# A change to a kernel

A Trainium2 kernel in raw Bass. Each change is traced through the code before it is run; then its result is given, and at the end why.

## The inputs

From the reference program:

~~~python
D_MODEL = 1024
BATCH = 1
SEQ = 512
DEPTH = 1
N_MIXERS = 2
N_META = 16
FOX_HEADS = 16
FOX_HEAD_DIM = D_MODEL // FOX_HEADS
FOX_Q_BLOCK = 128
HGRN_EXPAND = 128
HGRN_HEADS = D_MODEL // HGRN_EXPAND
HGRN_DK = HGRN_EXPAND
HGRN_DV = D_MODEL // HGRN_HEADS
HGRN_CHUNK = 64
FFN_HIDDEN = -(-8 * D_MODEL // (3 * 256)) * 256
N_FOX = (DEPTH + N_MIXERS - 1) // N_MIXERS
N_HGRN = DEPTH // N_MIXERS
EPS = 1e-6
GLA_HEADS = 4
GLA_DK = D_MODEL // 2 // GLA_HEADS
GLA_DV = D_MODEL // GLA_HEADS
GLA_GATE_RANK = 16
GLA_GATE_TAU = 16.0
GLA_CHUNK = 64
GLA_IN = 2 * GLA_HEADS * GLA_DK + GLA_HEADS * GLA_DV + GLA_GATE_RANK + GLA_HEADS * GLA_DV
MLA_HEADS = 8
MLA_NOPE = 128
MLA_ROPE = 64
MLA_V = D_MODEL // MLA_HEADS
MLA_Q_LORA = D_MODEL // 4
MLA_KV_LORA = D_MODEL // 8
MLA_IN = MLA_Q_LORA + MLA_KV_LORA + MLA_ROPE
MLA_SCALE = (MLA_NOPE + MLA_ROPE) ** -0.5
ROPE_THETA = 10000.0
Q_BLOCK = 128
MOE_GROUPS = 8
MOE_PER_GROUP = 8
MOE_EXPERTS = MOE_GROUPS * MOE_PER_GROUP
def setup_inputs(seed=0):
    out = dict(first_inputs(seed))
    for name, value in second_inputs(seed + 1).items():
        if name != "x":
            out[name + "_2"] = value
    return out
def setup_inputs(seed=0):
    import zlib
    import numpy as np
    out = dict(_drawn_inputs(seed))
    spreads = {}
    factors = {'attn_norm': 3.454, 'fox_q_norm': 5.936, 'fox_k_norm': 4.235, 'ffn_norm': 4.125}
    for name, (base, spread) in spreads.items():
        noise = np.random.default_rng([zlib.crc32(name.encode()), seed]).standard_normal(out[name].shape)
        drawn = base * np.exp(spread * noise) if base else spread * noise
        out[name] = __import__('jax').numpy.asarray(drawn.astype(out[name].dtype))
    for name, factor in factors.items():
        out[name] = (out[name] * factor).astype(out[name].dtype)
    return out
~~~

## The kernel

This version passes the check below. Parts that the changes do not touch are left out, as marked.

~~~python
from contextlib import ExitStack
import concourse.bass as bass
from concourse import mybir
F32 = mybir.dt.float32
F32R = mybir.dt.float32r
I32 = mybir.dt.int32
U32 = mybir.dt.uint32
ALU = mybir.AluOpType
ACT = mybir.ActivationFunctionType
AX = mybir.AxisListType.X
P = 128
EPS = 1e-6
NEG = -1e30
W_SLOTS = 2
CK_SLOTS = 4
# ... lines 16 to 21 left out
        self.eng, self.sem, self.n = eng, sem, 0
# ... lines 23 to 33 left out
def program(nc, x, meta_tokens, attn_norm, ffn_norm, final_norm, fox_w_in, fox_b_f, fox_q_norm, fox_k_norm,
            fox_w_out, ffn_w_in, ffn_w_out, attn_norm_2, ffn_norm_2, final_norm_2, gla_w_in, gla_w_gate,
            gla_b_gate, gla_out_norm, gla_w_o, moe_w_group, moe_w_expert, moe_w1, moe_w3, moe_w2, out):
    _, SEQ, D = x.shape
    META = meta_tokens.shape[0]
    T = SEQ // P
    KD = D // P
    HEADS = fox_b_f.shape[1]
    HD = D // HEADS
    PAIRS = HEADS // 2
    L = META + SEQ
    FH = ffn_w_out.shape[1]
    FT = FH // P
    GH = 4
# ... lines 48 to 62 left out
    assert (META, HD, GK, GV, KF) == (16, 64, 128, 256, 2) and KD == 8 and T == 4
    c_dram = nc.dram_tensor("c_dram", [HEADS, L], F32)
    with ExitStack() as ctx:
        def sb(name, cols, dt=F32):
            return ctx.enter_context(nc.sbuf_tensor(name, [P, cols], dt))
        def sem(name):
            return ctx.enter_context(nc.semaphore(name))
        ps = ctx.enter_context(nc.psum_tensor("ps", [P, 8 * 512], F32))
        def bank(b, n=1):
            return ps[:, b * 512:(b + n) * 512]
# ... lines 73 to 75 left out
        wring, wsplit = with_halves("wring", W_SLOTS * 4096 + CK_SLOTS * 1024, W_SLOTS * 4096, CK_SLOTS * 1024)
# ... lines 77 to 80 left out
        mkv = sb("mkv", 2 * D)
# ... lines 82 to 91 left out
        ident = sb("ident", P)
# ... lines 93 to 108 left out
        decay, ssg = small(GH * NCH), small(3 * GH * T)
        half = sb("half", 2 * GH)
        alrT = xn_t[:, 0:SEQ]
        reset = xn_t[:, SEQ:2 * SEQ]
        xres = xres_t[:, :].rearrange("p (t d) -> p t d", t=T)
        hT = wring[:, W_SLOTS * 4096:].rearrange("p (k s) -> p k s", k=KD)
        hTh = [hTr[:, k * SEQ:(k + 1) * SEQ] for k in range(KD)]
        xn = xn_t[:, :].rearrange("p (t d) -> p t d", t=T)
        hTm = arena[:, 3584:3584 + KD * META].rearrange("p (k s) -> p k s", k=KD)
        hTm_h, hTm_l = (hTm2[:, i * KD * META:(i + 1) * KD * META].rearrange("p (k s) -> p k s", k=KD) for i in range(2))
        qkvg = big[:, :].rearrange("p (t n) -> p t n", t=T)
        metax = big[0:META, 0:D]
        metan = big[0:META, D:2 * D]
        at = [0]
        def part(n):
            at[0] += n
            return arena[:, at[0] - n:at[0]]
        qa, ka = (part(SEQ).rearrange("p (t d) -> p t d", t=T) for _ in range(2))
        KTm = part(PAIRS * META)
        QT = [part(SEQ) for _ in range(2)]
        KT = [part(L) for _ in range(2)]
        assert at[0] <= 3328
        cT = KT[0][0:HEADS, :]
        tail = W_SLOTS * 4096
        KEYS = [META + P * (i + 1) for i in range(T)]
# ... lines 134 to 145 stand in the diff
        newton = arena[:, 4096:4096 + 9 * HEADS]
        gain_rows = arena[0:NGAIN, 0:P]
        fT = arena[:, 1536:1536 + SEQ]
        early_halves = [(arenar[:, a:a + 512], arenar[:, b:b + 512]) for a, b in ((0, 512), (1152, 2176), (3712, 4224))]
        sg = [arena[:, 0:512], arena[:, 512:1024]]
        prod = [arena[:, 1024:1536], arena[:, 1536:2048]]
        FA = FT // 4 * 2 + 2
        act_h = [bigr[:, f * SEQ:(f + 1) * SEQ] for f in range(FA)]
        act_l = [bigr[:, (FA + f) * SEQ:(FA + f + 1) * SEQ] for f in range(FA)]
        hTl_first = [bigr[:, (k // 2) * 4 * D + 3 * D + (k % 2) * SEQ:(k // 2) * 4 * D + 3 * D + (k % 2 + 1) * SEQ] for k in range(KD)]
        hTl_later = [bigr[:, 12288 + k * SEQ:12288 + (k + 1) * SEQ] for k in range(KD)]
        qT = big[:, 0:2048].rearrange("p (h s) -> p h s", h=GH)
        kT = big[:, 2048:4096].rearrange("p (h s) -> p h s", h=GH)
        gz = big[:, 4096:6144].rearrange("p (h s) -> p h s", h=GH)
        gg = big[:, 6144:8192].rearrange("p (h s) -> p h s", h=GH)
        gv = big[:, 8192:12288].rearrange("p (t n) -> p t n", t=T)
        gr = xn
        qiT, ksT = gz, gg
        kst = mkv[:, :].rearrange("p (h t d) -> p h t d", h=GH, t=T)
        tmp1, D1, D2 = (arena[:, 4096 + 512 * i:4608 + 512 * i] for i in range(3))
        Ex = [arena[:, 2048 + 512 * i:2560 + 512 * i] for i in range(4)]
        atm = arena[:, 0:2048].rearrange("p (h t s) -> p h t s", h=GH, t=T)
        St = arena[:, 4096:6144].rearrange("p (h b v) -> p h b v", h=GH, b=2)
        s_w = [sem(f"weights_in_{i}") for i in range(W_SLOTS)]
        s_wf = sem("forget_weights_in")
# ... lines 171 to 184 left out
        s_gain = sem("gain_columns_ready")
        s_row = sem("gainrow_in")
        s_row2 = sem("later_gainrow_in")
        s_cst = sem("constants_made")
        s_pool = sem("pool_self")
        s_ms = sem("mean_square_ready")
        s_pw = sem("root_taken")
        s_dve = sem("dve_self")
        s_act = sem("act_self")
        s_ss = sem("squares_summed")
        s_xn = sem("normed")
        s_tp = sem("transposed")
        s_tpA = sem("transposed_out_act")
        s_tpD = sem("transposed_out_dve")
        s_mB = sem("proj_done")
        s_eA = sem("proj_out_act")
        s_eD = sem("proj_out_dve")
        s_sqh = sem("head_squares")
        s_rs = sem("head_rstd")
        s_hr = sem("head_roots")
        s_lf = sem("forget_log")
        s_c = sem("decay_ready")
        s_cd = sem("decay_rows_stored")
        s_cb = [[sem(f"decay_rows_in_{i}_{t}") for t in range(T)] for i in range(2)]
# ... lines 209 to 214 stand in the diff
        s_sp = sem("last_keys_read")
        s_mx = sem("row_max_ready")
        s_exp = sem("probs_ready")
        s_pn = sem("probs_normed")
        s_T = sem("probs_transposed")
        s_ptA = sem("probsT_out_act")
        s_pv = sem("pv_done")
        s_prod = sem("attn_out_gated")
        s_ohi = sem("attn_out_high_half")
        s_olo = sem("attn_out_low_half")
        s_mO = sem("outproj_done")
        s_res = sem("residual_added")
        s_mH = sem("gate_up_done")
        s_silu = sem("silu_done")
        s_hid = sem("hidden_ready")
        s_x2 = sem("x2_ready")
        s_yg = sem("row_times_final_norm")
        s_mG = sem("gla_proj_done")
        s_gA = sem("gla_proj_out_act")
        s_gD = sem("gla_proj_out_dve")
        s_er = sem("gla_gate_silu")
        s_gdv = sem("gla_dve_step")
        s_gac = sem("gla_act_step")
        s_gpl = sem("gla_pool_step")
# ... lines 239 to 306 left out
        def add_tile(name, cols, parts, release=None, ends=None, hold=None):
# ... lines 308 to 310 left out
            view = wring[:, slot * 4096:slot * 4096 + k * cols].rearrange("p (k n) -> p k n", k=k)
# ... lines 312 to 326 left out
        unitsB = []
        for name, j in (("k", 0), ("f", 0), ("k", 1), ("q", 0), ("q", 1), ("g", 0), ("g", 1), ("v", 0), ("v", 1)):
            c0 = {"q": 0, "k": D, "v": 2 * D, "g": 3 * D, "f": 4 * D}[name] + j * 512
            if name == "f":
                unitsB += [("f", 0, 0, "D"), ("ft", 0, 0, "D")]
                chunk_at["f0"] = len(chunks)
                chunks.append(("f0", None))
                released.append((s_mB, len(unitsB) - 1))
                tile_at["f0"], tile_ready["f0"] = fweights, (s_wf, 16)
            else:
                if (name, j) in META_EARLY:
                    unitsB.append((name, j, T, "A"))
                unitsB += [(name, j, t, "A" if name == "g" else "AD"[t % 2]) for t in range(T)]
                ends = (s_mB, len(unitsB))
                if (name, j) == ("k", 0):
                    unitsB.append((name, j, T, "A"))
                hold = (s_mB, len(unitsB)) if name in "kv" else None
                if (name, j) == ("v", 1):
                    v1_done, hold = hold, (s_olo, PAIRS)
                add_tile(f"{name}{j}", 512, [(0, KD, 0, W0[:, :, c0:c0 + 512])], ends=ends, hold=hold)
            if (name, j) == ("k", 1):
                unitsB.append(("c", 0, 0, "D"))
            elif (name, j) == ("q", 0):
                unitsB += [("ct", 0, 0, "D"), ("cm", 0, 0, "D")]
        first_of = {v[:2]: u for u, v in reversed(list(enumerate(unitsB)))}
        unit_of = {v[:3]: u for u, v in enumerate(unitsB)}
# ... lines 353 to 395 left out
        rtw = mkv[:, 0:KD * NR].rearrange("p (k n) -> p k n", k=KD)
# ... lines 397 to 412 left out
        def high_half(act, c):
# ... lines 414 to 421 left out
            if c == attn_end:
                act.wait_ge(s_qkt, 2 * PAIRS + 1)
                act.wait_ge(s_S, NS - T)
                act.wait_ge(s_mx, 2 * (NS - T))
            if c == attn_end + len(early_halves):
                act.wait_ge(s_pv, 2 * PAIRS)
                act.wait_ge(s_mx, 2 * NS)
            act.copy(hi, src).then_inc(s_hi, 1)
# ... lines 430 to 454 left out
            return row_part(hTr[:, :], t, i)
        def row_low(t, i):
            return row_part(bigr[:, 12288:12288 + KD * SEQ], t, i)
        def row_bank(t, i):
            return bank(ROW_BANKS[t][i]).rearrange("p (k s) -> p k s", k=4)
        def read_done(h, c):
            if c == 0:
                return h + 1
            if c == NCH - 1:
                return c * GH + h + 1
            return GH + (c - 1) // 2 * 2 * GH + 2 * h + (c - 1) % 2 + 1
        def headbank(h):
            return 1 + h % 2 * 2
        def evacs(units, u):
            return sum(v[3] == units[u][3] for v in units[:u + 1])
        def tile_wait(pe, name):
            s, n = tile_ready[name]
            pe.wait_ge(s, n)
        NS = PAIRS * T
        OB, QB = 6, 7
        def sbank(s, e, a, b):
            if a >= 512:
                return bank((s % 2) * 2 + e)[:, a - 112:b - 112]
            return bank((1 - s % 2) * 2 + e)[:, a:b]
# ... lines 479 to 485 stand in the diff
            return s_ptA, 2 * s + e + 1
        block = ctx.enter_context(nc.Block())
        at13 = [big[:, 0:4096], big[:, 6144:10240], wring[:, 0:4096], wring[:, 4096:8192], big[:, 12288:16384], hT_t[:, :]]
        at2 = [big[:, 4096:6144], big[:, 10240:12288], wring[:, tail:tail + 2048], wring[:, tail + 2048:tail + 4096], mkv[:, :]]
        def w13_slot(i):
            return at13[i].rearrange("p (g k n) -> p g k n", g=2, k=KD)
        def w2_slot(i):
            return at2[i].rearrange("p (k n) -> p k n", k=KF)
        W1 = moe_w1[0].rearrange("e (p k) n -> e p (k n)", k=KD)
        W3 = moe_w3[0].rearrange("e (p k) n -> e p (k n)", k=KD)
        WW2 = moe_w2[0].rearrange("e (p k) n -> e p (k n)", k=KF)
        BUNCHES = EXPERTS // BUNCH
        R = BUNCH * C
        assert R == P and EXPERTS % BUNCH == 0
        HG, YG = P // 2, D // 4
        msg = [arena[:, i * HG:(i + 1) * HG] for i in range(2)]
        mhid = [arena[:, 128 + i * HG:128 + (i + 1) * HG] for i in range(2)]
        mhT = [arena[:, 256 + i * 64:256 + i * 64 + KF * C] for i in range(2)]
        place = arena[:, 384:384 + R]
        val, gate2, gate_more, vrel, vover, gates = (arena[:, 512 + i * 2 * T:512 + (i + 1) * 2 * T] for i in range(6))
        gatecol = arena[:, 560:560 + BUNCHES + 1]
        placecol, gate_tmp, first_here = (arena[:, 578 + i:579 + i] for i in range(3))
        Y, Yhi, Ylo = arena[:, 640:640 + D], arenar[:, 1664:1664 + D], arenar[:, 2688:2688 + D]
        xeT = arena[:, 3712:3712 + KD * R].rearrange("p (k r) -> p k r", k=KD)
# ... lines 510 to 553 left out
        ohp = arena[:, 640 + T * NR + 3 * T * EXPERTS:640 + T * NR + 5 * T * EXPERTS].rearrange("p (a n) -> p a n", a=2 * T)
        ovm = arena[:, 1664:1664 + SPILL * EXPERTS].rearrange("p (i n) -> p i n", n=EXPERTS)
        gi_u = sb("gi_u", 8 * T, U32)
        ei_u = sb("ei_u", 8 * T, U32)
        ovf_i = sb("ovf_i", SPILL + 1, I32)
        @block.sync
        def _(sp):
            for t in range(T):
                sp.dma_start(xres[:, t, :], x[0, t * P:(t + 1) * P, :]).then_inc(s_x[t], 16)
            def decay_rows(p, i):
                if p >= 2:
                    sp.wait_ge(s_mx, 2 * (T * (p - 2) + i + 1))
                rows = c_dram[2 * p:2 * p + 2, 0:KEYS[i]].unsqueeze(0).to_broadcast([P, 2, KEYS[i]])
                sp.dma_start(cb[p % 2][i], rows).then_inc(s_cb[p % 2][i], 16)
            for w, (slot, dmas, release) in enumerate(tiles):
                name = tile_names[w]
                if name == "g1":
                    sp.wait_ge(s_eD, evacs(unitsB, first_of["cm", 0]))
                    sp.dma_start(c_dram[:, :], cT).then_inc(s_cd, 16)
                elif name == "wo0":
                    sp.wait_ge(s_mB, first_of["f", 0] + 1)
                    sp.dma_start(gainrow[:, :], final_norm.rearrange("(a n) -> a n", a=1).to_broadcast([P, D])).then_inc(s_row, 16)
                    sp.wait_ge(s_cd, 16)
                    sp.wait_ge(s_hr, 3)
                    for i in range(T):
# ... lines 579 to 584 stand in the diff
                        decay_rows(s // T, s % T)
                if w >= W_SLOTS:
                    sp.wait_ge(*tiles[w - W_SLOTS][2])
                for dst, src in dmas:
                    if w == 0:
                        for k in range(0, KD, 4):
                            sp.dma_start(dst[:, k:k + 4, :], src[:, k:k + 4, :]).then_inc(s_w[slot] if k else s_first, 16)
                    else:
                        sp.dma_start(dst, src).then_inc(s_w[slot], 16)
                if w == 0:
                    sp.dma_start(fweights, W0[:, :, 4 * D + HEADS - C:4 * D + HEADS]).then_inc(s_wf, 16)
                if w == W_SLOTS - 1:
                    sp.dma_start(bf[:, :], fox_b_f.to_broadcast([P, HEADS])).then_inc(s_small, 16)
                    sp.dma_start(outn[:, :], gla_out_norm.to_broadcast([P, GV])).then_inc(s_small, 16)
                    sp.wait_ge(s_wz, 1)
                    for g in range(4):
                        sp.dma_start(wgate[g * C:g * C + RANK, :], gla_w_gate[0]).then_inc(s_small, 16)
            def gate_up_in(e, j, last=None):
                w13 = w13_slot(j)
                if last is not None:
                    sp.wait_ge(s_gu, last)
                for g, src in enumerate((W1, W3)):
                    sp.dma_start(w13[:, g, :, :].rearrange("p k n -> p (k n)"), src[e]).then_inc(s_e13[j], 16)
            def down_in(e, j, last=None):
                if last is not None:
# ... lines 610 to 651 left out
        def _(act):
# ... lines 653 to 659 left out
            for i, v in enumerate((fox_q_norm, fox_k_norm)):
                for e in range(2):
                    act.dma_start(gain_rows[rows + i:rows + i + 1, e * HD:(e + 1) * HD], v).then_inc(s_gin, 16)
# ... lines 663 to 676 left out
                    act.activation(hTh[k], bank(k), ACT.Copy,
                                   scale=gain[:, k:k + 1] if gain is not None else 1.0).then_inc(s_tpA, 1)
            def high_halves(first, end, before):
                for c in range(first, end):
                    before(c)
                    high_half(act, c)
            act.wait_ge(s_meta, 16)
            squares(0, T, metax, META)
            for t in range(T):
                act.wait_ge(s_x[t], 16)
                squares(0, t, xres[:, t, :])
            high_halves(0, 2, lambda c: None)
            act.wait_ge(s_gain, 2)
            tp_out(0, gcols[:, 0:KD])
            def headsq(n, src, rows=P):
                if n >= 2:
                    act.wait_ge(s_rs, n - 1)
                act.activation(scr[n % 2][0:rows, :], src, ACT.Square).then_inc(s_sqh, 1)
            def proj_out(tile):
                for u, (name, j, t, eng) in enumerate(unitsB):
                    if eng == "A" and (name, j) == tile:
                        act.wait_ge(s_mB, u + 1)
                        if name == "g":
                            act.activation(gateT[j * T + t], bank(u % 8), ACT.Sigmoid).then_inc(s_eA, 1)
                            continue
# ... lines 702 to 708 stand in the diff
            g_at = chunk_at["g0"]
            def before_chunk(c):
                for tile in (("k", 0), ("k", 1), ("q", 0), ("q", 1), ("g", 0), ("g", 1), ("v", 0)):
                    if chunk_at[f"{tile[0]}{tile[1]}"] + KD - 1 + CK_SLOTS == c:
                        proj_out(tile)
                if c == chunk_at["k1"] + KD - 1:
                    act.wait_ge(s_lf, 1)
                    act.activation(zt[:, :], zt[:, :], ACT.Exp).then_inc(s_lf, 1)
                    act.wait_ge(s_lf, 2)
                    act.activation(zt[:, :], zt[:, :], ACT.Ln, bias=1.0).then_inc(s_lf, 1)
                n = c - (g_at + CK_SLOTS)
                if n == 0:
                    act.wait_ge(s_eA, evacs(unitsB, first_of["q", 1] + 2))
                    act.wait_ge(s_eD, evacs(unitsB, first_of["q", 1] + 3))
                if 0 <= n < 2 * T:
                    headsq(n, qkvg[:, n % T, n // T * D:(n // T + 1) * D])
                elif n == 2 * T:
                    headsq(n, mkv[0:META, 0:D], META)
                if c == chunk_at["g1"] + KD - 1:
                    act.wait_ge(s_rs, 10)
                    act.activation(rsq[:, :], ssq[:, :], ACT.Ln).then_inc(s_hr, 1)
                    act.wait_ge(s_hr, 1)
                    act.activation(rsq[:, :], rsq[:, :], ACT.Exp, scale=-0.5).then_inc(s_hr, 1)
            high_halves(CK_SLOTS, attn_end, before_chunk)
            act.wait_ge(s_small, 16 * 6)
# ... lines 734 to 736 left out
            act.activation(KTm, bank(3)[:, 0:PAIRS * META], ACT.Copy, scale=kgain).then_inc(s_qkA, 1)
            def qk_out(p, i):
                act.wait_ge(s_qkt, 2 * p + i + 2)
                if p >= 2:
                    act.wait_ge(s_S, T * (p - 1))
                src = bank(QB if p else 1 + i)
                if i == 0:
                    act.activation(QT[p % 2], src, ACT.Copy, scale=qgain).then_inc(s_qkA, 1)
                else:
                    if p == 0:
                        act.wait_ge(s_qkA, 2)
                    act.copy(KT[p % 2][:, 0:META], KTm[:, p * META:(p + 1) * META])
                    act.activation(KT[p % 2][:, META:L], src, ACT.Copy, scale=kgain).then_inc(s_qkA, 1)
            def exps(s):
                n = META + P * (s % T + 1)
                for e in range(2):
                    act.wait_ge(s_mx, 2 * s + e + 1)
                    v = Pb[s % 3][e][:, 0:n]
                    act.activation(v, v, ACT.Exp, scale=-1.0, bias=mxn[:, 2 * s + e:2 * s + e + 1],
                                   accum_out=rsum[:, 2 * s + e:2 * s + e + 1]).then_inc(s_exp, 1)
            def pt_out(s):
                i = s % T
                q = slice(i % 2 * P, (i % 2 + 1) * P)
                if i % 2 == 0:
                    wait(act, s_pv, 2 * (s // T - 1) + i // 2 + 1)
                if s == 2:
                    act.wait_ge(s_stage, 4)
# ... lines 764 to 770 stand in the diff
                act.wait_ge(s_prod, p + 1)
                act.copy(hTh[p], prod_o).then_inc(s_ohi, 1)
            qk_out(0, 0)
            act.wait_ge(s_cd, 16)
            qk_out(0, 1)
            proj_out(("v", 1))
            exps(0)
            for s in range(NS):
                p, i = divmod(s, T)
                if s + 1 < NS:
                    exps(s + 1)
                if i == 2 and p:
                    out_high(p - 1)
                pt_out(s)
                if i < 2 and p + 1 < PAIRS:
                    qk_out(p + 1, i)
                if p == PAIRS - 1 and i == 0:
                    high_half(act, attn_end)
                if p == PAIRS - 1 and i == 2:
                    high_half(act, attn_end + 1)
                    high_half(act, attn_end + 2)
            out_high(PAIRS - 1)
            def norm(n, done):
                for t in range(T):
                    act.wait_ge(*done(t))
# ... lines 796 to 840 left out
            def before_gla(c):
# ... lines 842 to 849 left out
                for h, (j, k) in enumerate(HEAD_AT):
                    if c == chunk_at[f"gr{j}"] - ffn_end + k + CK_SLOTS:
                        act.wait_ge(s_gU, 2 * h + 1)
                        act.copy(kst[:, h, :, :], bank(headbank(h)).rearrange("p (t d) -> p t d", t=T)).then_inc(s_kst, 1)
# ... lines 854 to 861 left out
            def rows_out(t):
                for i in range(2):
                    act.wait_ge(s_rt, 2 * t + i + 1)
                    act.copy(row_high(t, i), row_bank(t, i)).then_inc(s_rtA, 1)
# ... lines 866 to 880 left out
            def turned_out(t):
                if t == 3:
                    act.wait_ge(s_lg, 2)
                for i in range(2):
                    act.wait_ge(s_tt, 2 * t + i + 1)
                    act.copy(tile_turned(t)[:, 4 * i:4 * i + 4, :], bank(TURN_BANKS[t % 2][i]).rearrange("p (k s) -> p k s", k=4)).then_inc(s_tc, 1)
# ... lines 887 to 900 left out
            act.copy(cnt, bank(LOGIT_BANKS[1])[:, 2 * EXPERTS:3 * EXPERTS]).then_inc(s_cntc, 1)
            def tokens_out(g, n):
                act.wait_ge(s_G, g * 2 + n + 1)
                act.copy(G[:, n * 512:(n + 1) * 512], bank(n)).then_inc(s_Ge, 1)
            def xT_out(g, i, b):
                act.wait_ge(s_xTp, g * 2 + i + 1)
                act.copy(xeT[:, 4 * i:4 * i + 4, :].rearrange("p k r -> p (k r)"), bank(b)).then_inc(s_xT, 1)
            def placesT_out(g, i, b):
                act.wait_ge(s_ST, g + 1)
                act.copy(S4[i], bank(b)).then_inc(s_S4, 1)
# ... lines 911 to 915 left out
            def y_out(b, j, rows):
                act.wait_ge(s_my, b + 1)
                for n in range(2):
                    last = act.copy(rows[:, n * YG:(n + 1) * YG], bank(6 + j % 2)[n * C:(n + 1) * C, 0:YG])
# ... lines 920 to 1002 left out
        def _(pe):
            def transposes(n, ready, added=0):
                if added:
                    pe.wait_ge(s_res, added)
                for t in range(T):
                    pe.wait_ge(*ready(t))
                    for k in range(KD):
                        last = pe.transpose(bank(k)[:, t * P:(t + 1) * P], xn[:, t, k * P:(k + 1) * P], ident[:, :])
# ... lines 1011 to 1026 left out
            pe.transpose(bank(6)[:, 0:NGAIN], gain_rows, ident[0:NGAIN, 0:NGAIN]).then_inc(s_gT, 1)
            pe.wait_ge(s_xn, 1)
            for k in range(KD):
                last = pe.transpose(bank(7)[:, k * META:(k + 1) * META], metan[:, k * P:(k + 1) * P], ident[0:META, 0:META])
# ... lines 1031 to 1033 left out
            def free(units, u, sA, sD):
                if u >= 8:
                    v = u - 8
                    pe.wait_ge(sA if units[v][3] == "A" else sD, evacs(units, v))
# ... lines 1038 to 1068 left out
            def meta_rows(name, j):
                u = unit_of[name, j, T]
                free(unitsB, u, s_eA, s_eD)
                for k in range(KD):
                    for g in range(4):
                        last = pe.matmul(bank(u % 8)[32 * g:32 * g + META, 0:P], hTm[:, k, :], tile_at[f"{name}{j}"][:, k, g * P:(g + 1) * P],
                                         start=(k == 0), stop=(k == KD - 1), skip_group_check=True)
                last.then_inc(s_mB, 1)
            def forget_by_head():
# ... lines 1078 to 1080 left out
                free(unitsB, u, s_eA, s_eD)
                free(unitsB, u + 1, s_eA, s_eD)
# ... lines 1083 to 1086 left out
            def in_groups(o, w, hTl):
                for a in range(0, KD, 4):
                    for n, half in enumerate((hTl, hTh)):
                        for g in range(4):
                            last = pe.matmul(o[g * C:(g + 1) * C, :], w[:, a + g, :], half[a + g].bitcast(F32), start=(a == 0 and n == 0),
                                             stop=(a == 4 and n == 1), skip_group_check=True)
                return last
            def forget_by_token():
                u = first_of["ft", 0]
                pe.wait_ge(s_eD, evacs(unitsB, u - 1))
# ... lines 1097 to 1100 left out
            def cumulated():
                pe.wait_ge(s_lf, 4)
                u = first_of["c", 0]
                free(unitsB, u, s_eA, s_eD)
# ... lines 1105 to 1114 left out
            def decay_rows():
                u = first_of["ct", 0]
                pe.wait_ge(s_c, 1)
                free(unitsB, u, s_eA, s_eD)
                for t in range(T):
                    last = pe.transpose(bank(u % 8)[0:HEADS, t * P:(t + 1) * P], ncc[:, t * HEADS:(t + 1) * HEADS], ident[:, :])
                last.then_inc(s_mB, 1)
                free(unitsB, u + 1, s_eA, s_eD)
                pe.transpose(bank((u + 1) % 8)[0:HEADS, 0:META], ncc[0:META, T * HEADS:(T + 1) * HEADS],
                             ident[0:META, 0:META]).then_inc(s_mB, 1)
            def meta_keys():
                pe.wait_ge(s_kam, 1)
                pe.wait_ge(s_eA, evacs(unitsB, unit_of["v", 0, T - 2]))
                pe.wait_ge(s_eD, evacs(unitsB, unit_of["v", 0, T - 1]))
                for p in range(PAIRS):
                    last = pe.transpose(bank(3)[:, p * META:(p + 1) * META], mkv[0:META, p * P:(p + 1) * P], ident[0:META, 0:META])
                last.then_inc(s_qkt, 1)
            def qk(p, i):
# ... lines 1133 to 1137 left out
                b = bank(QB if p else 1 + i)
                for t in range(T):
                    last = pe.transpose(b[:, t * P:(t + 1) * P], (qa, ka)[i][:, t, :], ident[:, :])
                last.then_inc(s_qkt, 1)
            def scores(s):
                p, i = divmod(s, T)
                n = META + P * (i + 1)
                if i == 0:
                    pe.wait_ge(s_qkA, 2 * p + 3)
                if s >= 2:
                    pe.wait_ge(s_mx, 2 * (s - 1))
                if i == 0 and p:
                    pe.wait_ge(s_sp, p)
                mid = [0, n - P * ((i + 1) // 2), min(n, 512)] if i else [0, n]
                todo = [(s, a, b) for a, b in zip(mid, mid[1:])] + ([(s + 1, 512, L)] if i == T - 2 else [])
                for r, a, b in todo:
                    for e in range(2):
                        d = slice(e * HD, (e + 1) * HD)
                        last = pe.matmul(sbank(r, e, a, b), QT[p % 2][d, r % T * P:(r % T + 1) * P], KT[p % 2][d, a:b], start=True, stop=True)
                last.then_inc(s_S, 1)
            def ptrans(s):
                i = s % T
                for e in range(2):
                    pe.wait_ge(s_pn, 2 * s + e + 1)
                    if s:
                        pe.wait_ge(*probsT_out(s - 1, e))
                    v = Pb[s % 3][e]
                    for j in range(i + 1):
                        last = pe.transpose(ptbank(e)[:, P * j:P * (j + 1)], v[:, META + P * j:META + P * (j + 1)], ident[:, :])
# ... lines 1167 to 1190 stand in the diff
                    cumulated()
                elif name == "ct":
                    decay_rows()
                elif name == "f":
                    forget_by_head()
                else:
                    project(unitsB, (name, j) == ("k", 0), name, j, 0, hTl_first, name != "g", s_eA, s_eD, s_mB)
                    if (name, j) == ("k", 0):
                        meta_rows(name, j)
            def banks_free(units, sA, sD):
                pe.wait_ge(sA, sum(v[3] == "A" for v in units))
                pe.wait_ge(sD, sum(v[3] == "D" for v in units))
            def early_sums(k):
                w = chunk("wo0", k)
                if k == 0:
                    pe.wait_ge(s_mx, 2 * NS)
                pe.wait_ge(s_olo, k + 1)
                for t in range(T):
                    last = three(bank(t), cut((hTh[k], hTl_first[k]), t * P, (t + 1) * P), w, k == 0, False)
                last.then_inc(s_ck, 1)
            pe.wait_ge(s_qkA, 3)
            scores(0)
            banks_free(unitsB, s_eA, s_eD)
            scores(1)
            for s in range(NS):
# ... lines 1216 to 1223 left out
                if i < 2 and p + 1 < PAIRS:
# ... lines 1225 to 1227 left out
            pv(PAIRS - 1, 1)
# ... lines 1229 to 1257 left out
            def attn_banks():
                pe.wait_ge(*probsT_out(NS - 1, 1))
                pe.wait_ge(s_prod, PAIRS)
# ... lines 1261 to 1263 left out
            def rows_turned(t):
# ... lines 1265 to 1269 left out
                for i in range(2):
                    for q in range(4):
                        k = 4 * i + q
                        last = pe.transpose(bank(ROW_BANKS[t][i])[:, q * P:(q + 1) * P], xn[:, t, k * P:(k + 1) * P], ident[:, :])
# ... lines 1274 to 1353 left out
            def head_units(h):
# ... lines 1355 to 1360 left out
                for t in range(T):
                    last = pe.transpose(bank(headbank(h))[:, t * P:(t + 1) * P], ksT[:, h, t * P:(t + 1) * P], ident[:, :])
# ... lines 1363 to 1367 left out
            for j in range(2):
                for k in range(KD):
                    w = chunk(f"gr{j}", k)
                    for t in range(T):
                        if k == 0 and j == 0:
                            pe.wait_ge(s_gD, evacs(unitsG, max(u for u, v in enumerate(unitsG) if v[:3] == ("v", 0, t))))
# ... lines 1374 to 1391 left out
            def in_tile(t):
                for h in range(GH):
                    if t >= 2:
                        pe.wait_ge(s_go, (t - 2) * GH + (h | 1) + 1)
                    last = pe.matmul(obank(h, t), atm[:, h, t, :], gv[:, t, h * GV:(h + 1) * GV], start=(h % 2 == 0), stop=False,
                                     skip_group_check=True)
                    if t == 0:
                        last.then_inc(s_in, 1)
            def from_states(cs):
                for h in range(GH):
                    for c in cs:
                        rows = slice(c % 2 * CH, (c % 2 + 1) * CH)
                        pe.wait_ge(s_S2, (c - 1) * GH + h + 1)
                        pe.matmul(obank(h, c // 2)[rows, :], qiT[:, h, c * CH:(c + 1) * CH], St[:, h, c % 2, :],
                                  start=False, stop=(c % 2 == 1), skip_group_check=True).then_inc(s_in, 1)
# ... lines 1407 to 1420 left out
            def turned(t):
                pe.wait_ge(s_res, 28 + t + 1)
                for i in range(2):
                    wait(pe, s_tc, 2 * (t - 2) + i + 1)
                    for q in range(4):
                        k = 4 * i + q
                        last = pe.transpose(bank(TURN_BANKS[t % 2][i])[:, q * P:(q + 1) * P], xres[:, t, k * P:(k + 1) * P], ident[:, :])
# ... lines 1428 to 1442 left out
            def added_up(p, parts):
                for i, (m, v, at) in enumerate(parts):
                    n = v.shape[1]
                    last = pe.matmul(bank(LOGIT_BANKS[p])[:, at * EXPERTS:(at + n) * EXPERTS].rearrange("p (t n) -> p t n", t=n), m[:, :], v,
                                     start=(i == 0 and at == 0), stop=(i == len(parts) - 1), skip_group_check=True)
# ... lines 1448 to 1467 left out
            def xT(g, i, b):
                pe.wait_ge(s_Ge, g * 2 + 2)
                v = G.rearrange("p (m k) -> p k m", k=KD)
                for k in range(4):
                    last = pe.transpose(bank(b)[:, k * R:(k + 1) * R], v[:, 4 * i + k, :], ident[:, :])
                last.then_inc(s_xTp, 1)
            def placesT(g, b):
                for t in range(T):
                    last = pe.transpose(bank(b)[:, t * P:(t + 1) * P], one_hots(g)[1][:, t, :], ident[:, :])
                last.then_inc(s_ST, 1)
            def gate_up(j, slot, r, ready):
                w13 = w13_slot(slot)
                o = bank(2 + j % 2)
                for k in range(KD):
# ... lines 1482 to 1484 left out
                    for i in range(4):
                        last = pe.matmul(o[i * C:(i + 1) * C, 0:2 * HG], xeT[:, k, r * C:(r + 1) * C], w[:, :, i // 2, :, i % 2],
                                         start=(k == 0), stop=(k == KD - 1), skip_group_check=True)
# ... lines 1488 to 1492 left out
            def hidden(j):
                for i in range(2):
                    r = slice(i * HG, (i + 1) * HG)
                    last = pe.matmul(bank(4)[r, 0:HG], mhid[j % 2], ident[:, r], start=True, stop=True, skip_group_check=True)
# ... lines 1497 to 1501 left out
            def down(j, slot):
                w2 = w2_slot(slot)
                for k in range(KF):
                    for n in range(4):
                        last = pe.matmul(bank(6 + j % 2)[n * C:(n + 1) * C, 0:YG], mhT[j % 2][:, k * C:(k + 1) * C], w2[:, k, n * YG:(n + 1) * YG],
                                         start=(k == 0), stop=(k == KF - 1), skip_group_check=True)
# ... lines 1508 to 1656 left out
            pe.wait_ge(s_myD, EXPERTS)
            for i in range(8):
                t, n = divmod(i, 2)
                wait(pe, s_add, 8 * (BUNCHES - 1) + i - 1)
                pe.matmul(bank(n), gated_places[:, t * P:(t + 1) * P], Y[:, n * 512:(n + 1) * 512], start=True, stop=True).then_inc(s_cm, 1)
        @block.vector
        def _(dve):
            me = Count(dve, s_dve)
            roots = Count(dve, s_ms)
            def rms_scale(dst, src, n):
                roots.inc(dve.tensor_scalar(dst, src, 1.0 / n, EPS, ALU.mult, ALU.add))
                dve.wait_ge(s_pw, roots.n)
            def tp_out(n, gain):
                for k in range(KD):
                    dve.wait_ge(s_tpA, KD * n + k + 1)
                    lo = (hTl_later if n else hTl_first)[k]
                    if gain is not None:
                        dve.scalar_tensor_tensor(out=lo, in0=bank(k), scalar=gain[:, k:k + 1], in1=hTh[k], op0=ALU.mult,
                                                 op1=ALU.subtract).then_inc(s_tpD, 1)
                    else:
                        dve.tensor_tensor(lo, bank(k), hTh[k], ALU.subtract).then_inc(s_tpD, 1)
            def normed_tile(t, n_ss):
                dve.wait_ge(s_ss, n_ss)
                rms_scale(rstd[:, t:t + 1], ss[:, t:t + 1], D)
                dve.tensor_scalar(xn[:, t, :], xres[:, t, :], rstd[:, t:t + 1], None, ALU.mult).then_inc(s_xn, 1)
# ... lines 1682 to 1687 stand in the diff
            def root_of_tile(t):
                dve.wait_ge(s_ss, t + 2)
                root_of(rstd[:, t:t + 1], ss[:, t:t + 1])
            def scaled_tile(t):
                dve.wait_ge(s_pw, t + 2)
                dve.tensor_scalar(xn[:, t, :], xres[:, t, :], rstd[:, t:t + 1], None, ALU.mult).then_inc(s_xn, 1)
            dve.wait_ge(s_ss, 1)
            root_of(rstd[0:META, T:T + 1], ss[0:META, T:T + 1])
            root_of_tile(0)
            dve.wait_ge(s_pw, 1)
            dve.tensor_scalar(metan, metax, rstd[0:META, T:T + 1], None, ALU.mult).then_inc(s_xn, 1)
            root_of_tile(1)
            scaled_tile(0)
            dve.wait_ge(s_gT, 1)
            dve.tensor_copy(gcol[:, :], bank(6)[:, 0:NGAIN]).then_inc(s_gain, 1)
            dve.wait_ge(s_tp, 1)
            dve.wait_ge(s_gain, 1)
            dve.tensor_tensor(hTm, bank(7)[:, 0:KD * META].rearrange("p (k s) -> p k s", k=KD),
                              gcols[:, 0:KD].unsqueeze(2).to_broadcast([P, KD, META]), ALU.mult).then_inc(s_tpD, 1)
            root_of_tile(2)
            scaled_tile(1)
            root_of_tile(3)
            scaled_tile(2)
            dve.tensor_scalar(qgain, qgain, float(HD) ** -0.5, None, ALU.mult).then_inc(s_gain, 1)
            scaled_tile(3)
# ... lines 1713 to 1718 left out
            dve.tensor_reduce(sel[:, :], ident[:, :].rearrange("p (g n) -> p n g", g=4)[:, C - H:C, :], AX, ALU.add).then_inc(s_sel, 1)
            for u, (name, j, t, eng) in enumerate(unitsB):
# ... lines 1721 to 1726 left out
                elif name == "ft":
# ... lines 1728 to 1731 left out
                    dve.wait_ge(s_eD, evacs(unitsB, u))
# ... lines 1733 to 1735 left out
                elif name == "c":
# ... lines 1737 to 1740 left out
                    dve.wait_ge(s_eD, evacs(unitsB, u))
                    dve.tensor_scalar(ncc[:, :], cc[:, :], -1.0, None, ALU.mult).then_inc(s_c, 1)
                elif name == "ct":
                    dve.wait_ge(s_c, 1)
                    dve.tensor_copy(cT[:, META:L], b[0:H, :]).then_inc(s_eD, 1)
                elif name == "cm":
                    dve.tensor_copy(cT[:, 0:META], b[0:H, 0:META]).then_inc(s_eD, 1)
                else:
                    o = {"q": 0, "k": D, "v": 2 * D}[name] + j * 512
                    dve.tensor_copy(qkvg[:, t, o:o + 512], b).then_inc(s_eD, 1)
                if (name, j, t) == ("q", 1, T - 1):
# ... lines 1752 to 1757 left out
                    dve.tensor_scalar(ssq[:, :], ssq[:, :], 1.0 / HD, EPS, ALU.mult, ALU.add).then_inc(s_rs, 1)
# ... lines 1759 to 1764 left out
            def rowmax(s):
# ... lines 1766 to 1772 left out
                for m, (a, b) in enumerate(cuts):
                    for e in range(2):
# ... lines 1775 to 1778 left out
                        ins = dve.tensor_tensor_reduce(out=Pb[s % 3][e][:, a:b], in0=sbank(s, e, a, b), in1=bias, scale=-1.0,
# ... lines 1780 to 1791 left out
            def normed_probs(s):
# ... lines 1793 to 1795 left out
                for e in range(2):
                    v = Pb[s % 3][e][:, 0:n]
                    dve.tensor_scalar(v, v, rinv[:, 2 * s + e:2 * s + e + 1], None, ALU.mult).then_inc(s_pn, 1)
            def gated(p):
# ... lines 1800 to 1802 left out
                dve.tensor_tensor(prod_o, bank(OB), gateT[p], ALU.mult).then_inc(s_prod, 1)
# ... lines 1804 to 1811 left out
            gated(PAIRS - 1)
# ... lines 1813 to 1916 left out
            dve.wait_ge(s_gA, evacs(unitsG, zl))
# ... lines 1918 to 2240 left out
        def _(pool):
            me = Count(pool, s_pool)
            me.inc(pool.memset(ident[:, :], 0.0))
# ... lines 2244 to 2248 left out
            me.inc(pool.memset(half[:, :], -0.5))
            me.wait()
            one_row = [[1, P]]
            me.inc(pool.affine_select(out=ident[:, :], in_=ident[:, :], compare_op=ALU.not_equal, fill=1.0, base=0,
# ... lines 2253 to 2266 left out
            def root(v):
                pool.wait_ge(s_ms, rooted.n + 1)
                rooted.inc(pool.tensor_tensor(v, v, half[0:v.shape[0], 0:v.shape[1]], ALU.pow))
# ... lines 2270 to 2281 left out
            def stage(p, i):
                if p:
                    pool.wait_ge(s_qkt, 2 * (p - 1) + i + 2)
                for t in range(T):
                    src = qkvg[:, t, i * D + p * P:i * D + (p + 1) * P].rearrange("p (e d) -> p e d", e=2)
                    last = pool.tensor_tensor((qa, ka)[i][:, t, :].rearrange("p (e d) -> p e d", e=2), src,
                                              (rq, rk_)[i][:, t, 2 * p:2 * p + 2].unsqueeze(2).to_broadcast([P, 2, HD]), ALU.mult)
# ... lines 2289 to 2304 left out
            mk = mkv[0:META, 0:D].rearrange("p (h d) -> p h d", h=H)
            pool.tensor_tensor(mk, mk, rsq[0:META, 8 * H:9 * H].unsqueeze(2).to_broadcast([META, H, HD]), ALU.mult).then_inc(s_kam, 1)
            low_halves(c + 6, attn_end)
            masked_rows(0)
            for p in range(PAIRS):
                if p + 1 < PAIRS:
# ... lines 2311 to 2313 left out
                if p == PAIRS - 1:
# ... lines 2315 to 2318 left out
            out_low(PAIRS - 1)
# ... lines 2320 to 2333 left out
            for h in range(GH):
                low_halves(ends[h - 1] if h else ffn_end + CK_SLOTS, ends[h])
                if h == 0:
                    pool.wait_ge(s_x2, T)
                    pool.dma_start(gainrow[:, :], ffn_norm_2.to_broadcast([P, D])).then_inc(s_row2, 16)
                    pool.wait_ge(s_gD, evacs(unitsG, kl))
# ... lines 2340 to 2389 left out
~~~

## The check

Each version is built for the chip and then run in the instruction-level simulator with its race detector on. The run must end, and the outputs must be finite and agree with the reference within bounds. A version can fail by a data race, a semaphore race, a deadlock, NaN or inf, wrong values, a read of memory that it has not written, or a refusal by the build. The simulator fills memory that was never written with NaN and refuses most reads of bytes that still belong to an earlier tile.

## Change 1, to the kernel above

~~~diff
--- before.py
+++ after.py
@@ -134,12 +134,16 @@
         CB = sum(KEYS)
         cbs = [arena[:, 3328:3328 + 2 * CB], wring[:, tail:tail + 2 * CB]]
         cb = [[v[:, 2 * sum(KEYS[i + 1:]):2 * sum(KEYS[i:])].rearrange("p (e s) -> p e s", e=2) for i in range(T)] for v in cbs]
-        Pb = [[wring[:, 4096 + (2 * i + e) * L:4096 + (2 * i + e + 1) * L] for e in range(2)] for i in range(3)]
+        Pb2 = [wring[:, 4096 + 2 * i * L:4096 + 2 * (i + 1) * L] for i in range(3)]
+        Pb = [[v.rearrange("p (s e) -> p s e", e=2)[:, :, e] for e in range(2)] for v in Pb2]
         prod_o = wring[:, 4096 + 6 * L:4096 + 6 * L + SEQ]
         at_pt = tail + 2 * CB
         PT_first = [wring[:, at_pt + e * SEQ:at_pt + (e + 1) * SEQ].rearrange("p (j q) -> p j q", j=2) for e in range(2)]
         PT_last = [qkvg[:, :, e * D:e * D + 2 * P] for e in range(2)]
-        PTm = [mkv[0:META, i * 4 * P:(i + 1) * 4 * P].rearrange("p (e q) -> p e q", e=2) for i in range(2)]
+        PTm = [mkv[0:2 * META, i * 2 * P:(i + 1) * 2 * P] for i in range(2)]
+        mv = mkv[0:2 * META, D:2 * D]
+        mv_of = [mv.rearrange("(s e) (p f d) -> s e p f d", e=2, f=2, p=PAIRS)[:, e, :, e, :] for e in range(2)]
+        mv_in = mkv[64:64 + META, D:2 * D].rearrange("s (p e d) -> s p e d", p=PAIRS, e=2)
         assert at_pt + 2 * SEQ <= W_SLOTS * 4096 + CK_SLOTS * 1024 and 3328 + 2 * CB <= 6144
         gateT = [xn_t[:, p * SEQ:(p + 1) * SEQ] for p in range(PAIRS)]
         scr = [arena[:, 4096:5120], arena[:, 5120:6144]]
@@ -209,6 +213,8 @@
         s_cbm = sem("decay_rows_masked")
         s_stage = sem("pair_staged")
         s_kam = sem("meta_keys_normed")
+        s_mvz = sem("meta_values_zeroed")
+        s_mvo = sem("meta_values_by_head")
         s_qkt = sem("pair_transposed")
         s_qkA = sem("pair_qT_kT_ready")
         s_S = sem("scores_ready")
@@ -479,7 +485,7 @@
         def ptbank(e):
             return bank(4 + e)
         def ptmbank(i):
-            return bank(QB)[0:META, P:3 * P] if i >= 2 else ptbank(1)[0:META, 2 * P:4 * P]
+            return bank(QB)[0:2 * META, P:2 * P] if i >= 2 else ptbank(1)[0:2 * META, 2 * P:3 * P]
         def turned_probs(i, e):
             return (PT_first, PT_last)[i // 2][e]
         def probsT_out(s, e):
@@ -579,6 +585,10 @@
                         if i == T - 1:
                             sp.wait_ge(s_mB, unit_of["v", 1, T] + 1)
                         decay_rows(0, i)
+                    sp.wait_ge(s_eA, evacs(unitsB, unit_of["v", 1, T]))
+                    sp.wait_ge(s_mvz, 1)
+                    for e in range(2):
+                        sp.dma_start(mv_of[e], mv_in[:, :, e, :]).then_inc(s_mvo, 16)
                 elif name == "wo1":
                     sp.wait_ge(*v1_done)
                     for s in range(T, NS):
@@ -702,7 +712,8 @@
                         o = {"q": 0, "k": D, "v": 2 * D}[name] + j * 512
                         if t == T:
                             for g in range(4):
-                                last = act.copy(mkv[0:META, o - D + g * P:o - D + (g + 1) * P], bank(u % 8)[32 * g:32 * g + META, 0:P])
+                                r = 0 if name == "k" else 64
+                                last = act.copy(mkv[r:r + META, o - D + g * P:o - D + (g + 1) * P], bank(u % 8)[32 * g:32 * g + META, 0:P])
                             last.then_inc(s_eA, 1)
                         else:
                             act.copy(qkvg[:, t, o:o + 512], bank(u % 8)).then_inc(s_eA, 1)
@@ -764,7 +775,7 @@
                 for e in range(2):
                     act.wait_ge(s_T, 2 * s + e + 1)
                     if e:
-                        act.copy(PTm[i // 2][:, :, q], ptmbank(i).rearrange("p (e q) -> p e q", e=2))
+                        act.copy(PTm[i // 2][:, q], ptmbank(i))
                     act.copy(turned_probs(i, e)[:, 0:i + 1, q],
                              ptbank(e)[:, 0:P * (i + 1)].rearrange("p (j q) -> p j q", j=i + 1)).then_inc(s_ptA, 1)
             def out_high(p):
@@ -1167,24 +1178,23 @@
                     if e:
                         if i == 2:
                             pe.wait_ge(s_qkA, min(2 * p + 5, 2 * PAIRS + 1))
-                        for f in range(2):
-                            last = pe.transpose(ptmbank(i)[:, f * P:(f + 1) * P], Pb[s % 3][f][:, 0:META], ident[:, :])
+                        last = pe.transpose(ptmbank(i), Pb2[s % 3][:, 0:2 * META], ident[:, :])
                     last.then_inc(s_T, 1)
             def pv(p, half):
                 i = 2 * half + 1
                 pe.wait_ge(*probsT_out(p * T + i, 1))
                 if half == 0 and p:
                     pe.wait_ge(s_prod, p)
-                for j in range(-1, i + 1):
+                if (p, half) == (0, 0):
+                    pe.wait_ge(s_mvo, 32)
+                pe.matmul(bank(OB)[:, (i - 1) * P:(i + 1) * P], mv[:, p * P:(p + 1) * P], PTm[half], start=True, stop=False,
+                          skip_group_check=True)
+                for j in range(i + 1):
                     for e in range(2):
                         h = 2 * p + e
                         o = bank(OB)[e * HD:(e + 1) * HD, (i - 1 if j < i else i) * P:(i + 1) * P]
-                        if j < 0:
-                            last = pe.matmul(o, mkv[0:META, D + h * HD:D + (h + 1) * HD], PTm[half][:, e, :], start=True, stop=False,
-                                             skip_group_check=True)
-                        else:
-                            last = pe.matmul(o, qkvg[:, j, 2 * D + h * HD:2 * D + (h + 1) * HD], turned_probs(i, e)[:, j, 0 if j < i else P:2 * P],
-                                             start=False, stop=(j == i), skip_group_check=True)
+                        last = pe.matmul(o, qkvg[:, j, 2 * D + h * HD:2 * D + (h + 1) * HD], turned_probs(i, e)[:, j, 0 if j < i else P:2 * P],
+                                         start=False, stop=(j == i), skip_group_check=True)
                 last.then_inc(s_pv, 1)
             for name, j in (("k", 0), ("f", 0), ("k", 1), ("c", 0), ("q", 0), ("ct", 0), ("q", 1), ("g", 0), ("g", 1), ("v", 0), ("v", 1)):
                 if name == "c":
@@ -1682,6 +1692,7 @@
             dve.memset(gain_rows, 1.0).then_inc(s_gz, 1)
             dve.memset(zf[:, :], 0.0).then_inc(s_gz, 1)
             dve.memset(wgate[:, :], 0.0).then_inc(s_wz, 1)
+            dve.memset(mv, 0.0).then_inc(s_mvz, 1)
             me.link(dve.memset(ssq[:, :], 1.0))
             def root_of(v, mean):
                 roots.inc(dve.tensor_scalar(v, mean, 1.0 / D, EPS, ALU.mult, ALU.add))
~~~

### Trace

1. Hunks in diff order.
 - Views: `Pb2[i]` is `wring` columns 4096+2iL to 4096+2(i+1)L. `Pb[i][e]` becomes its stride-2 half. `PTm[i]` becomes `mkv[0:32, 256i:256i+256]`. New are `mv`, `mv_of` and `mv_in` on `mkv`.
 - Semaphores: `s_mvz`, `s_mvo`.
 - `ptmbank`: 32 rows by 128 columns in bank 5 or bank 7.
 - SP: two waits and two DMAs at the end of the "wo0" branch.
 - ACT: the meta copy goes to row 64 for v. The `PTm` copy is 2-D.
 - PE: one meta transpose per s, and one meta matmul per `pv`, which waits on `s_mvo`.
 - DVE: memset of `mv`.

2. Does the interleaved `Pb` keep its footprint? L = 16+512 = 528. Three slots of 1056 columns fill 4096 to 7264, and `prod_o` starts at 4096+6L = 7264. The total is unchanged. `Pb[i][e][:, a:b]` is [128, b-a] with step 2. Rowmax writes it, `exps` rewrites it in place, and `normed_probs` scales it. All are fp32 operands whose dim 0 steps one row, so each is legal. Closed by the view arithmetic.

3. Can the two heads of a slot now collide? Head e owns columns 2k+e, so ACT on one head and DVE or PE on the other touch different words. The ranges interleave but share no byte. Each printed operation addresses only its own head, except the meta transpose. That transpose reads both heads and stands under `if e:`, after `pe.wait_ge(s_pn, 2 * s + e + 1)` with e=1, so the count is 2s+2 and both heads are scaled.

4. What does the meta transpose give? `Pb2[s % 3][:, 0:2 * META]` is [128, 32], column 2k+e being meta key k of head e. The result is [32, 128], row 2k+e, matching `ptmbank`. For i<2 it lies in bank 5 columns 256:384, while the other transposes fill columns 0 to at most 256. For i>=2 it lies in bank 7 columns 128:256, behind the existing `s_qkA` wait at i==2. For s=3 the rewrite follows `probsT_out(2, 1)`, i.e. `s_ptA` at 6. That increment is on the ACT copy after the `PTm` copy, and ACT is a strict FIFO. The bank is drained first.

5. Does `PTm` hold all that the matmul reads? i=0 writes columns 0:128 of `PTm[0]`, i=1 writes 128:256; i=2 and i=3 do the same for `PTm[1]`. Every write covers rows 0 to 31. `pv(p, half)` waits for `s_ptA` of s = 4p+2·half+1, e=1, which the ACT stream reaches after both copies. Reuse is held by `wait(act, s_pv, 2 * (s // T - 1) + i // 2 + 1)`: for s=4 that is `s_pv` at 1, so `pv(0,0)` has finished. The first write overlays the meta keys in rows 0:16. `meta_keys` transposed those before ACT made `KTm`, earlier in ACT's stream. No early overwrite remains.

6. Who writes `mv`? DVE zeroes `mkv[0:32, 1024:2048]` and raises `s_mvz`. ACT puts v meta rows in `mkv[64:80, 1024:2048]`, from o-D = 1024+512j. The keys still go to rows 0:16, columns 0:1024. SP then waits for `s_mvz` at 1 and for `s_eA` at the count of unit ("v",1,T). Are both v tiles included? ACT runs `proj_out` in unit order and v0 precedes v1, so the count covers both. The last of four copies carries the increment, and ACT completes in queue order.

7. Are the DMA views right? `mv_of[e]` has row 2s+e and columns 128p+64e+d, shape [16, 8, 64]. `mv_in[:, :, e, :]` has row 64+s and columns 128p+64e+d, same shape. The destination's partition movement is entirely in dim 0, with a step of two rows; later dims stay within the row. The Trainium skill warns that a DMA mis-addresses when a non-leading dim steps partitions, which neither side does. The one-row step requirement is worded for compute engines; for a DMA's leading dim the skill does not state it. Source rows 64 to 79 and destination rows 0 to 31 are disjoint, as are the two destinations. Both DMAs end before `s_mvo` reaches 32, and PE waits for exactly 32, so an intermediate count cannot release it.

8. Does the new SP wait close a cycle? SP must see ACT run `proj_out(("v", 1))`, which follows `qk_out(0, 0)`, the `s_cd` wait and `qk_out(0, 1)`. `s_cd` comes from the store issued at "g1". `qk_out` needs PE transposes of Pool's staged q and k, from tiles loaded earlier. The first things SP holds back are the wo0 load and the pair-1 decay rows. The first printed consumers of wo0 are `high_half(act, attn_end)`, when p is the last pair, and the early sums. The pair-0 decay rows are issued before the wait. On PE, `banks_free` precedes `scores(1)`, so all v evacuations are finished before the first `pv`. The chain runs one way.

9. Is the matmul equal to the removed one? `mv[:, p*128:(p+1)*128]` is [32,128] and `PTm[half]` [32,256], giving [128,256]. Output row 64e+d sums v(k, head 2p+e, d) times row 2k+e; rows of the other head multiply zeros. Memset zeros times finite probabilities add nothing. K = 32 on both operands, both starting at partition 0. The output of 256 fp32 is within one bank.

10. Does `start=True` over all four quadrants lose anything? The skill says the first matmul of a group clears the bits of the whole bank in the quadrants written. For half 0 it comes before every j matmul of both heads, and it sets the bits of columns 0:256. Those then accumulate with `start=False`. For half 1, columns 256:512 are set, and half 0's data stays although its bits go; its sums were already complete. For p>0, `s_prod` at p protects the bank from overwriting before the gate reads it.

11. Removed waits and later users: the old meta loop carried no waits of its own. Later views of `mkv` (`rtw`, `kst`, the last of `at2`) have partly omitted guards. Their old guard already had to follow PE's meta reads. The DMA reads of rows 64 to 79 precede those PE reads through `s_mvo`. Omitted early lines could touch `mkv`, but no printed one writes its right half before the memset.

12. No step yields a failure. The riskiest new access is PE's read of `mv`, assembled by memset, ACT copy and two partition-strided DMAs. `pe.wait_ge(s_mvo, 32)`, behind SP's waits on `s_eA` and `s_mvz`, orders it. Remaining doubt is the builder's treatment of the two-row partition step and the omitted lines. The forecast is a pass.

Verdict before the run: it passes the check (chance of passing: 83 in 100).

### Result

The version was refused by the build.

~~~text
AssertionError: Cannot rearrange SBTensorHandle or PSumTensorHandle across different partitions
  line 2398, in kernel: program(nc, *args)
  line 145, in program: mv_of = [mv.rearrange("(s e) (p f d) -> s e p f d", e=2, f=2, p=PAIRS)[:, e, :, e, :] for e in range(2)]
~~~

## Why change 1 failed

Another version passed the same check. Against the failing version:

~~~diff
--- before.py
+++ after.py
@@ -142,7 +142,7 @@
         PT_last = [qkvg[:, :, e * D:e * D + 2 * P] for e in range(2)]
         PTm = [mkv[0:2 * META, i * 2 * P:(i + 1) * 2 * P] for i in range(2)]
         mv = mkv[0:2 * META, D:2 * D]
-        mv_of = [mv.rearrange("(s e) (p f d) -> s e p f d", e=2, f=2, p=PAIRS)[:, e, :, e, :] for e in range(2)]
+        mv_of = [mkv[e:2 * META:2, D:2 * D].rearrange("s (p f d) -> s p f d", p=PAIRS, f=2)[:, :, e, :] for e in range(2)]
         mv_in = mkv[64:64 + META, D:2 * D].rearrange("s (p e d) -> s p e d", p=PAIRS, e=2)
         assert at_pt + 2 * SEQ <= W_SLOTS * 4096 + CK_SLOTS * 1024 and 3328 + 2 * CB <= 6144
         gateT = [xn_t[:, p * SEQ:(p + 1) * SEQ] for p in range(PAIRS)]
~~~

The build stops in `program` while it makes the views, before the engine blocks that use them. The blamed line is `mv_of = [mv.rearrange("(s e) (p f d) -> s e p f d", e=2, f=2, p=PAIRS)[:, e, :, e, :] for e in range(2)]`. Here `mv = mkv[0:2 * META, D:2 * D]` is an SBUF view of 32 partitions by 1024 columns. The pattern `(s e)` splits its leading dim, 32 partitions, into s = 16 and e = 2, so e becomes a second dim that steps one partition. The builder refuses this in `rearrange`: "Cannot rearrange SBTensorHandle or PSumTensorHandle across different partitions". The index `[:, e, :, e, :]`, which would leave partitions in dim 0 alone, comes only after the refused call.

The repair selects the partitions by a slice, `mkv[e:2 * META:2, D:2 * D]`, and then rearranges only the columns with `"s (p f d) -> s p f d"`. The selected elements are the same: rows e, e+2, up to 30+e, and columns 128p+64e+d. It therefore cures the refusal without changing what the DMAs move.

The deciding rule comes from the message. The SBUF page agrees for compute operands, which take partitions from dim 0 alone, and the DMA page warns of SBUF patterns whose later dims step partitions.

On a chip. The build refuses this version, so no program exists and nothing reaches a chip.

The trace in hindsight. Step 7 went wrong. It described the final shape: "The destination's partition movement is entirely in dim 0, with a step of two rows; later dims stay within the row." That holds after indexing, but the five-dim view that `rearrange` must first return was not examined. Written out, `(s e)` over `mkv[0:32]` gives dim 0 a step of two partitions and dim 1 a step of one partition. Dim 1 is exactly what the DMA page warns about, and the step cited that warning while testing only the indexed result. The other new views in the hunk split columns only, as `mv_in` does with `"s (p e d) -> s p e d"`, so the odd one out was visible in print.

Step 12's "No step yields a failure" and its forecast of a pass were therefore false. It placed part of its remaining doubt in "the builder's treatment of the two-row partition step". That came near, but the step itself was not the trouble: the passing version keeps it as `mkv[e:2 * META:2, D:2 * D]`. The trouble was the split of the partition dim.

To carry over. When a change in raw Bass adds a `rearrange` on a view of an `SBTensorHandle` or `PSumTensorHandle`, check the pattern before any indexing: if it splits the leading dim, as `(s e)` does here, the builder refuses it. A strided partition slice followed by a column-only rearrange reached the same elements in the version that passed.
